# A change to a kernel

A Trainium2 kernel in raw Bass. Each change is traced through the code before it is run; then its result is given, and at the end why.

## The inputs

From the reference program:

~~~python
D_MODEL = 1024
BATCH = 1
SEQ = 256
DEPTH = 2
DEC_BATCH = 8
DEC_SEQ = 1
PAST_LEN = 256
PAGE_SIZE = 128
NSA_HEADS = 8
NSA_GROUPS = 2
NSA_HPG = NSA_HEADS // NSA_GROUPS
HEAD_DIM = 64
SCALE = HEAD_DIM ** -0.5
CMP_LEN = 32
CMP_STRIDE = 16
CMP_HID = 2 * HEAD_DIM
SEL_LEN = 64
N_SEL = 16
WINDOW = 512
Q_BLOCK = 128
GLA_HEADS = 4
GLA_DK = D_MODEL // 4 // GLA_HEADS
GLA_DV = D_MODEL // 2 // GLA_HEADS
GLA_RANK = 16
GLA_TAU = 16.0
GLA_CHUNK = 64
D_FF = 4 * D_MODEL
N_KV_SLOTS = 4
ROPE_THETA = 10000.0
EPS = 1e-5
BIG = 1e6
DN_ALPHA = (2.0 * DEPTH) ** 0.25
DN_BETA = (8.0 * DEPTH) ** -0.25
SPLIT_SIZES = (NSA_HEADS * HEAD_DIM, 6 * NSA_GROUPS * HEAD_DIM, 3 * NSA_HEADS,
               GLA_HEADS * GLA_DK, GLA_HEADS * GLA_DK, GLA_HEADS * GLA_DV,
               GLA_RANK, GLA_HEADS * GLA_DV, 2 * D_MODEL)
SPLIT_POINTS = tuple(int(v) for v in np.cumsum(SPLIT_SIZES)[:-1])
D_IN = sum(SPLIT_SIZES)
kernel_name = 'nsa_gla_parallel_deepnorm_decode_step'
~~~

The reference program's inputs, by name, type and shape:

~~~text
x_prompt: float32 [1, 256, 1024]
x_sample: float32 [8, 1, 1024]
cache_nsa_kv: float32 [20, 2, 128, 4, 2, 64]
cache_win_kv: float32 [8, 2, 256, 2, 2, 64]
state_gla: float32 [8, 2, 4, 64, 128]
page_table: int32 [8, 2]
ln_in_g: float32 [1024]
ln_in_b: float32 [1024]
w_in: float32 [2, 1024, 4904]
cmp_k_pe: float32 [2, 32, 64]
cmp_k_w1: float32 [2, 2048, 128]
cmp_k_w2: float32 [2, 128, 64]
cmp_v_pe: float32 [2, 32, 64]
cmp_v_w1: float32 [2, 2048, 128]
cmp_v_w2: float32 [2, 128, 64]
gla_w_a2: float32 [2, 16, 256]
gla_b_a: float32 [2, 256]
gla_norm_g: float32 [2, 128]
w_nsa_up: float32 [2, 512, 1024]
w_gla_up: float32 [2, 512, 1024]
w_out: float32 [2, 1024, 1024]
ln1_g: float32 [2, 1024]
ln1_b: float32 [2, 1024]
mlp_w1: float32 [2, 1024, 4096]
mlp_w2: float32 [2, 4096, 1024]
ln2_g: float32 [2, 1024]
ln2_b: float32 [2, 1024]
~~~

## The kernel

This version passes the check below. Parts that the changes do not touch are left out, as marked.

~~~python
from contextlib import ExitStack
import concourse.bass as bass
from concourse import mybir
F32 = mybir.dt.float32
F32R = mybir.dt.float32r
I32 = mybir.dt.int32
ALU = mybir.AluOpType
ACT = mybir.ActivationFunctionType
AX = mybir.AxisListType.X
D = 1024
KD = D // 128
SEQ, NS = 256, 8
NT = SEQ + NS
# ... lines 14 to 33 left out
C_ID, C_ONE, C_ROT, C_CAUS, C_TRI, C_MID, C_AFT, C_GM = (128 * i for i in range(8))
# ... lines 35 to 41 left out
C_N = C_EPS + 1
V_L1G, V_L1B, V_L2G, V_L2B, V_GN, V_PEK, V_PEV, V_N = 0, 8, 16, 24, 32, 33, 49, 65
class Banks:
    def __init__(self, plan, ready, done, banks):
        self.plan, self.ready, self.done, self.banks = plan, ready, done, banks
# ... lines 47 to 49 left out
    def bank(self, name):
        return self.banks[self.at[name] % 2]
    def filled(self, l, name):
        return l * self.total + (self.at[name] + 1)
    def emptied(self, l, name):
        return l * self.total + (self.at[name] + 3)
# ... lines 56 to 66 left out
def build(nc, A, O):
# ... lines 68 to 79 left out
    t_plan = (["vec", "rope4", "rope5"] + sum([[f"rope{i}", f"kvt{i}"] for i in range(4)], []) + ["kvt4", "kvt5"]
# ... lines 81 to 83 left out
              + ["pt10", "pt11", "U10", "SU2"] + ["pt12", "pt13", "U11", "SU3"] + ["pt14", "pt15", "gost"])
# ... lines 85 to 87 left out
    with ExitStack() as ctx:
# ... lines 89 to 117 left out
        cst = sb("cst", [128, C_N])
        ident, ones = cst[:, C_ID:C_ID + 128], cst[:, C_ONE:C_ONE + 128]
        epsc = cst[:, C_EPS:C_EPS + 1]
        ptab = sb("ptab", [1, 16], I32)
        hT = sb("hT", [128, KD, NT])
# ... lines 123 to 199 left out
        qe, qm, km = (tmp(256).rearrange("p (h n) -> p h n", h=2) for _ in range(3))
# ... lines 201 to 210 left out
        tb = Banks(t_plan, sem("tr_ready"), sem("tr_done"), [pb("tr0"), pb("tr1")])
# ... lines 212 to 230 left out
        dve_link = Steps(sem("dve_link"), 0)
        act_link = Steps(sem("act_link"), 0)
        DVE_LINKS, ACT_LINKS = LINKS
        dve_link.per, act_link.per = DVE_LINKS, ACT_LINKS
# ... lines 235 to 305 left out
        def _(sp):
            sp.dma_start(cst[:, 0:C_ROT], A["consts"][:, 0:C_ROT]).then_inc(const_in, 16)
# ... lines 308 to 311 left out
            sp.dma_start(cst[:, C_ROT:C_N], A["consts"][:, C_ROT:C_N]).then_inc(tables_in, 16)
# ... lines 313 to 394 left out
        def _(pool):
# ... lines 396 to 410 left out
            with pool.Fori(0, LAYERS) as l:
# ... lines 412 to 462 left out
                def chunk_sums(i, res):
                    for c in range(1, KD):
                        for n, (dst, src, sem_, v) in enumerate(((sumx, hT, res.sem, res.at(l, c + 1)), (sumq, sq, ln_sq.sem, ln_sq.at(l, 8 * i + c + 1)))):
# ... lines 466 to 478 left out
        def _(pe):
            mm = nc.tensor.matmul
            pe.wait_ge(const_in, 16)
            pe.wait_ge(x_in, 64)
            def tr(out, in_, p0, np_):
                return nc.tensor.transpose(out, in_, cst[p0:p0 + np_, C_ID + p0:C_ID + p0 + np_])
# ... lines 485 to 497 left out
            mm(sc.banks[0][:, 0:NT], ones, sq[:, 0, :], start=True, stop=True).then_inc(ini["sum"], 1)
            pe.wait_ge(ini["add"], 6)
            mm(sc.banks[1][:, 0:NT], ones, sq[:, 0, :], start=True, stop=True).then_inc(ini["var"], 1)
            pe.wait_ge(tables_in, 16)
            with pe.Fori(0, LAYERS) as l:
                def wait(sem_, value):
                    pe.wait_ge(sem_, value)
                    pe.sem_inc(pe_passed, 1)
                def take(bk, name):
                    wait(bk.done, bk.free(l, name))
                    return bk.bank(name)
                def chunk(name, w, n, mv, k0=0, kn=KD, free=True, first=True, last=True, m=128):
                    bank = acc.bank(name)
                    if free:
                        pe.wait_ge(acc.done, acc.free(l, name))
                    for k in range(kn):
                        ins = mm(bank[0:m, 0:NT], w(k, n), mv(k), start=(first and k == 0), stop=(last and k == kn - 1))
# ... lines 515 to 522 left out
                hk = lambda k: hT[:, k, :]
                w = tile_in(T_Q)
                for k in range(KD):
                    pe.wait_ge(h_ready.sem, h_ready.at(l, k + 1))
                    for n in range(2):
                        if k == 0:
                            pe.wait_ge(acc.done, acc.free(l, f"q{n}"))
                        ins = mm(acc.bank(f"q{n}")[:, 0:NT], w(k, n), hk(k), start=(k == 0), stop=(k == KD - 1))
# ... lines 531 to 541 left out
                def split_chunk(name, w, n, hi, lo, k0=0, kn=KD, first=True, last=True):
                    bank = acc.bank(name)
                    if first:
                        wait(acc.done, acc.free(l, name))
                    for k in range(kn):
                        mm(bank[:, 0:NT], w[0](k0 + k, n), hi(k0 + k), start=(first and k == 0), stop=False)
                        mm(bank[:, 0:NT], w[0](k0 + k, n), lo(k0 + k), start=False, stop=False)
                        ins = mm(bank[:, 0:NT], w[1](k0 + k, n), hi(k0 + k), start=False, stop=(last and k == kn - 1))
# ... lines 550 to 552 left out
                def split_pair(names, w, hi, lo, wait_k):
                    banks = [take(acc, name) for name in names]
                    for k in range(KD):
                        wait_k(k)
                        for n in range(2):
                            o = banks[n][:, 0:NT]
                            mm(o, w[0](k, n), hi(k), start=(k == 0), stop=False)
                            mm(o, w[0](k, n), lo(k), start=False, stop=False)
                            ins = mm(o, w[1](k, n), hi(k), start=False, stop=(k == KD - 1))
# ... lines 562 to 570 left out
                def small_part(i):
                    if i == 0:
                        wait(wsm_in.sem, wsm_in.at(l, 32))
                    chunk("small", lambda k, n: wsm[:, 2 * i + k, :], 0, lambda k: hT[:, 2 * i + k, :], kn=2, free=(i == 0), first=(i == 0), last=(i == 3), m=56)
# ... lines 575 to 577 left out
                def rotate(i):
# ... lines 579 to 581 left out
                    mm(b[:, 0:NT], cst[:, C_ROT:C_ROT + 128], src, start=True, stop=True).then_inc(tb.ready, 1)
# ... lines 583 to 603 left out
                for s in range(NS):
# ... lines 605 to 621 left out
                    for br in range(2):
                        ins = mm(sc.bank(f"ssc{br}")[0:64, 0:NKEY], Qz[:, 1, s, :], kTs[:, s % 2, br, :], start=(s == 0), stop=(s == NS - 1))
# ... lines 624 to 639 left out
                for j, name in enumerate(("hidk", "hidv")):
# ... lines 641 to 644 left out
                    for lp in range(16):
                        wk = w[:, 128 * lp:128 * lp + 128]
                        rows = cmpT[:, j].rearrange("p g s (e c) -> p (g s) e c", e=8)[:, :, lp % 8, lp // 8:lp // 8 + NWIN]
                        mm(b[:, 0:270], wk, rows, start=(lp == 0), stop=(lp == 15))
                    wait(pe_sum.sem, pe_sum.at(l, j + 1))
                    mm(b[:, 272:273], pacc[:, j, :], ones[:, 0:1], start=True, stop=True).then_inc(sc.ready, 1)
# ... lines 651 to 657 left out
                for g in range(2):
                    ins = mm(b[64 * g:64 * g + 64, 0:135], w2[:, 0, :], hx[:, 0, 135 * g:135 * g + 135], start=True, stop=True)
                ins.then_inc(tb.ready, 1)
                wait(hid_g.sem, hid_g.at(l, 2))
                for i in range(3):
                    b = take(tb, f"vcmp{i}")
                    for s in range(4 * i, min(4 * i + 4, 9)):
                        for g in range(2):
                            o0 = (s - 4 * i) * 128 + 64 * g
                            ins = mm(b[0:NWIN, o0:o0 + 64], hx[:, 1, 135 * g + 15 * s:135 * g + 15 * s + 15], w2[:, 1, :],
                                     start=True, stop=True)
                    ins.then_inc(tb.ready, 1)
                for t in range(2):
                    wait(tb.done, tb.emptied(l, "kcmp"))
                    for g in range(GROUPS):
                        b = take(sc, f"csc{t}{g}")
                        for c in range(4):
                            ins = mm(b[:, 15 * c:15 * c + 15], qT[64 * g:64 * g + 64, c, 128 * t:128 * t + 128],
# ... lines 676 to 678 left out
                for s in range(NS):
                    ins = mm(b[0:64, 0:NWIN], Qz[:, 0, s, :], kc[:, 15 * s:15 * s + 15], start=(s == 0), stop=(s == NS - 1))
                ins.then_inc(sc.ready, 1)
                def scores(p):
                    t, c = p // 4, p % 4
                    bs = [take(sc, f"sc{2 * p + g}") for g in range(2)]
                    for br in range(2):
                        for g in range(2):
                            ins = mm(bs[g][:, 256 * br:256 * br + 128 * (t + 1)], qR[64 * g:64 * g + 64, c, 128 * t:128 * t + 128],
# ... lines 688 to 699 left out
                def values(p):
# ... lines 701 to 704 left out
                    for g in range(2):
                        mm(o[g], vc[:, 8, 64 * g:64 * g + 64], PTc[:, 4 * g + c, :], start=True, stop=False)
                    for br in range(2):
                        for kb in range(t + 1):
                            for g in range(2):
                                c0 = (3 + 2 * br) * 128 + 64 * g
                                end = br == 1 and kb == t
                                ins = mm(o[g], kvtok[:, kb, c0:c0 + 64], PT[:, g, br * (t + 1) + kb, :], start=False, stop=end)
# ... lines 713 to 720 left out
                def sample_probs():
# ... lines 722 to 728 left out
                    for br in range(2):
                        ins = mm(b[0:8, 64 * br:64 * br + 64], An[:, br, :], cst[0:64, C_ID:C_ID + 64], start=True, stop=True)
                    ins.then_inc(tb.ready, 1)
                def sample_values():
# ... lines 733 to 736 left out
                    for a in range(2):
                        quads = [(4 * a + j, b[32 * j:32 * j + 32, 128 * a:128 * a + 128]) for j in range(4)]
                        for br in range(2):
                            c0 = (3 + 2 * br) * 128
                            for s, o in quads:
                                mm(o, Pnflat[:, 64 * br + 8 * s:64 * br + 8 * s + 32], kvtok[0:8, 2, c0:c0 + 128], start=(br == 0), stop=False, skip_group_check=True)
                        for n in range(4):
                            for s, o in quads:
                                mm(o, PTflat[:, 64 * n + 8 * s:64 * n + 8 * s + 32], Vs[:, n // 2, s, n % 2, :], start=False, stop=False, skip_group_check=True)
                        for s, o in quads:
                            ins = mm(o, PTcs[:, 8 * s:8 * s + 32], vc[:, s, :], start=False, stop=True, skip_group_check=True)
# ... lines 748 to 754 left out
                def log_decays():
                    b = take(tb, "la01")
                    wait(acc.done, acc.emptied(l, "small"))
                    for g in range(2):
                        ins = mm(b[:, 256 * g:256 * g + 256], small[0:RANK + 1, 128 * g:128 * g + 128], wa2[:, :], start=True, stop=True)
                    ins.then_inc(tb.ready, 1)
                    b = take(tb, "la2")
                    mm(b[0:NS, 0:256], small[0:RANK + 1, SEQ:NT], wa2[:, :], start=True, stop=True).then_inc(tb.ready, 1)
# ... lines 763 to 768 left out
                def head_squares(i):
# ... lines 770 to 772 left out
                    mm(b[:, 0:n], ones, osq[:, 0:n], start=True, stop=True).then_inc(sc.ready, 1)
                def decays(t):
                    b = take(sc, f"gB{t}")
                    for hp in range(2):
                        ins = mm(b[:, 256 * hp:256 * hp + 256], xla[:, t, 128 * hp:128 * hp + 128], cst[:, C_TRI:C_TRI + 256], start=True, stop=True)
                    ins.then_inc(sc.ready, 1)
                    b = take(tb, f"aft{t}")
                    mm(b[:, 0:256], cst[:, C_AFT:C_AFT + 128], xla[:, t, :], start=True, stop=True).then_inc(tb.ready, 1)
                def gla_scores(t):
                    wait(g_q.sem, g_q.at(l, t + 1))
                    for h2 in range(2):
                        b = take(tb, f"gA{t}{h2}")
                        for hp in range(2):
                            ins = mm(b[:, 128 * hp:128 * hp + 128], km[64 * h2:64 * h2 + 64, hp, :], qm[64 * h2:64 * h2 + 64, hp, :], start=True, stop=True)
                        ins.then_inc(tb.ready, 1)
                def gla_update(t, ch):
                    b = take(tb, f"U{t}{ch}")
                    for hp in range(2):
                        for h2 in range(2):
                            h = 2 * hp + h2
                            ins = mm(b[64 * h2:64 * h2 + 64, 128 * hp:128 * hp + 128], kd[64 * ch:64 * ch + 64, 64 * h:64 * h + 64],
                                     gltok[64 * ch:64 * ch + 64, t, 256 + 128 * h:384 + 128 * h], start=True, stop=True)
                    ins.then_inc(tb.ready, 1)
                def gla_values(t):
                    bs = [take(ob, f"go{t}{h2}") for h2 in range(2)]
                    wait(tb.done, tb.emptied(l, f"gA{t}1"))
                    for h2 in range(2):
                        for hp in range(2):
                            h = 2 * hp + h2
                            mm(bs[h2][:, 128 * hp:128 * hp + 128], gltok[:, t, 256 + 128 * h:384 + 128 * h], gAs[:, h, :],
                               start=(hp == 0), stop=False, skip_group_check=True)
                    for ch in range(2):
# ... lines 805 to 808 left out
                        for h2 in range(2):
                            for hp in range(2):
                                c0 = 128 * hp + 64 * ch
                                ins = mm(bs[h2][:, c0:c0 + 64], Sp[64 * h2:64 * h2 + 64, (k - 1) % 2, hp, :],
                                         qe[64 * h2:64 * h2 + 64, hp, 64 * ch:64 * ch + 64],
                                         start=False, stop=(ch == 1 and hp == 1), skip_group_check=True)
                            if ch == 1:
                                ins.then_inc(ob.ready, 1)
                def sample_update(i):
                    wait(kz_d.sem, kz_d.at(l, i + 1))
                    b = take(tb, f"SU{i}")
                    for a in range(2):
                        for hp in range(2):
                            for h2 in range(2):
                                h, c0 = 2 * hp + h2, 256 * a + 128 * hp
                                ins = mm(b[64 * h2:64 * h2 + 64, c0:c0 + 128], kz[:, a, 64 * h:64 * h + 64],
                                         gltok[0:NS, 2, 256 + 128 * h:384 + 128 * h], start=True, stop=True)
                    ins.then_inc(tb.ready, 1)
                def sample_output():
                    wait(qs_d.sem, qs_d.at(l, 1))
                    wait(tb.done, tb.emptied(l, "SU3"))
                    b = take(ob, "gos")
                    for a in range(2):
                        for hp in range(2):
                            c0 = 256 * a + 128 * hp
                            for j in range(4):
                                s = 4 * a + j
                                ins = mm(b[32 * j:32 * j + 32, c0:c0 + 128], qsflat[:, 2 * (NS * hp + s):2 * (NS * hp + s) + 32], Sst[:, s, hp, :], start=True, stop=True)
                    ins.then_inc(ob.ready, 1)
                def sample_output_tr():
                    wait(ob.done, ob.emptied(l, "gos"))
                    b = take(tb, "gost")
                    for n in range(4):
                        ins = tr(b[:, 128 * n:128 * n + 128], go_sb[:, 128 * n:128 * n + 128], 0, 128)
                    ins.then_inc(tb.ready, 1)
                for k in range(9):
                    if k < 8:
                        scores(k)
                    if k == 5:
                        compressed_tr(1)
                    if k >= 1:
                        prob_tr(2 * k - 2)
                        prob_tr(2 * k - 1)
                    if 2 * k + 2 < 16:
                        gate_chunk(2 * k + 2)
                    if 1 <= k < 8:
                        values(k - 1)
                    if k == 0:
                        log_decays()
                        compressed_tr(0)
                    elif k == 1:
                        sample_probs()
                        sample_decays()
                        decays(0)
                    elif k == 2:
                        gla_scores(0)
                    elif k == 3:
                        sample_values()
                        gla_update(0, 0)
                        gla_update(0, 1)
                    elif k == 4:
                        gla_values(0)
                        sample_rows_tr()
                        decays(1)
                    elif k == 5:
                        head_squares(0)
                        gla_scores(1)
                    elif k == 6:
                        gla_update(1, 0)
                    elif k == 7:
                        gla_values(1)
                        gla_update(1, 1)
                    elif k == 8:
                        head_squares(1)
                        sample_output()
                        values(7)
                        sample_output_tr()
                    if k in updates_at:
                        sample_update(updates_at[k])
                    if 2 * k + 3 < 16:
                        gate_chunk(2 * k + 3)
                head_squares(2)
                wait(ob.done, ob.emptied(l, "o7"))
                wait(og_d.sem, og_d.at(l, 3))
                w = tile_in(T_UP)
                for n in range(2):
                    chunk(f"up{2 * n}", w, n, lambda k: onT[:, k, :], kn=4)
                    chunk(f"up{2 * n + 1}", lambda k, n: w(4 + k, n), n, lambda k: ogT[:, k, :], kn=4)
                wait(u_lo_d.sem, u_lo_d.at(l, 2))
                for i in range(1, 4):
                    w = split_in(T_UP + i)
                    for n in range(2):
                        for a in range(2):
                            split_chunk(f"up{4 * i + 2 * n + a}", w, n, lambda k: u_hi[:, k, :], lambda k: u_lo[:, k, :], k0=4 * a, kn=4)
                def norm_sums(i):
                    for n, (name, src) in enumerate((("m", sumx), ("v", sumq))):
# ... lines 905 to 910 stand in the diff
                    if i == 0:
                        split_pair(["out0", "out1"], w, hi, lo, lambda k: wait(m_lo_d.sem, m_lo_d.at(l, k + 1)))
                        continue
                    for n in range(2):
                        split_chunk(f"out{2 * i + n}", w, n, hi, lo)
                norm_sums(0)
                for i in range(16):
                    w = split_in(T_M1 + i)
                    hi, lo = (lambda k: h_hi[:, k, :]), (lambda k: h_lo[:, k, :])
                    if i == 0:
                        split_pair(["m1_0", "m1_1"], w, hi, lo, lambda k: wait(h_lo_d.sem, h_lo_d.at(l, k + 1)))
                        continue
                    for n in range(2):
                        split_chunk(f"m1_{2 * i + n}", w, n, hi, lo)
                for cg in range(4):
                    for kg in range(4):
                        w = split_in(T_M2 + 4 * cg + kg)
                        if cg == 0:
                            wait(hid_lo_d.sem, hid_lo_d.at(l, 8 * kg + 8))
                        for n in range(2):
                            ins = split_chunk(f"m2_{2 * cg + n}", w, n, lambda k: hid_hi[:, 8 * kg + k, :], lambda k: hid_lo[:, 8 * kg + k, :],
                                              first=(kg == 0), last=(kg == 3))
                        if kg < 3:
                            ins.then_inc(m2_part.sem, 1)
                norm_sums(1)
            pe.wait_ge(h_ready.sem, LAYERS * 16 + 8)
            for n in range(6):
                g, half = n // 2, n % 2
                c0, m = TG[g]
                if n >= 2:
                    pe.wait_ge(ini["trc"], 6 + n)
                for c in range(4):
                    ins = tr(tb.banks[n % 2][0:m, 128 * c:128 * c + 128], hT[:, 4 * half + c, c0:c0 + m], 0, 128)
                ins.then_inc(ini["tr"], 1)
        @block.scalar
        def _(act):
            A_ = nc.scalar.activation
            act.preload_act_table_set("natural_log_exp_and_others")
            act.sem_inc(acc.done, 2)
            act.sem_inc(sc.done, 2)
            act.sem_inc(ob.done, 2)
            act.wait_ge(ini["sum"], 1)
            A_(mu, sc.banks[0][:, 0:NT], ACT.Copy, scale=1.0 / D).then_inc(ini["mu"], 1)
            act.wait_ge(ini["cen"], 1)
            A_(sq[:, 0:4, :], hT[:, 0:4, :], ACT.Square).then_inc(ini["sq"], 1)
            act.wait_ge(ini["cen"], 2)
            A_(sq[:, 4:8, :], hT[:, 4:8, :], ACT.Square).then_inc(ini["sq"], 1)
            act.wait_ge(tables_in, 16)
            act.wait_ge(ini["var"], 1)
            A_(rs, sc.banks[1][:, 0:NT], ACT.Ln, scale=1.0 / D, bias=epsc).then_inc(ini["rs"], 1)
            act.wait_ge(ini["rs"], 1)
            A_(rs, rs, ACT.Exp, scale=-0.5).then_inc(ini["rs"], 1)
            for c in range(KD):
                act.wait_ge(ini["cen"], c + 3)
                A_(hT[:, c, :], hT[:, c, :], ACT.Identity, bias=lv[:, 8 + c:9 + c]).then_inc(h_ready.sem, 1)
            with act.Fori(0, LAYERS) as l:
                links = [0]
                def link(ins):
                    links[0] += 1
                    ins.then_inc(act_link.sem, 1)
                    act.wait_ge(act_link.sem, act_link.at(l, links[0]))
                def evac(name, dst, func=ACT.Copy, m=128, **kw):
                    act.wait_ge(acc.ready, acc.filled(l, name))
                    A_(dst, acc.bank(name)[0:m, 0:NT], func, **kw).then_inc(acc.done, 1)
                def split_hi(t, halves=(0, 1)):
                    if 0 in halves:
                        s, per, v = landed(t)
                        if split_no(t) >= 2 and t not in (SPLIT_B, SPLIT_B + 1):
                            act.wait_ge(*tile_used(l, t - 2))
                        act.wait_ge(s, l * per + v)
                    for a in halves:
                        A_(whi[split_no(t) % 2][:, 4 * a:4 * a + 4, :],
                           wt[t % RING][:, 1024 * a:1024 * a + 1024].rearrange("p (k n) -> p k n", k=4), ACT.Copy).then_inc(w_hi.sem, 1)
                act.wait_ge(h_ready.sem, h_ready.at(l, 8))
                for a in range(2):
                    A_(x_hi[:, 4 * a:4 * a + 4, :], hT[:, 4 * a:4 * a + 4, :], ACT.Copy).then_inc(x_hi_d.sem, 1)
                split_hi(1)
                split_hi(2)
                chunks = ([(f"q{i}", qT[:, i, :]) for i in range(4)] + [(f"kv{i}", kvT[:, i, :]) for i in range(6)]
                          + [(f"gla{i}", glT[:, i, :]) for i in range(4)])
# ... lines 991 to 996 left out
                link(A_(small[0:RANK, :], acc.bank("small")[0:RANK, 0:NT], ACT.Copy))
                A_(gateT[:, :], acc.bank("small")[32:56, 0:NT], ACT.Copy).then_inc(acc.done, 1)
                for s in range(NS):
# ... lines 1000 to 1003 left out
                    else:
                        i = s - 4
                        act.wait_ge(acc.ready, acc.filled(l, f"gr{i}"))
                        link(A_(gre[:, i, :], acc.bank(f"gr{i}")[:, 0:NT], ACT.Exp, scale=-1.0))
                        A_(grT[:, i, :], acc.bank(f"gr{i}")[:, 0:NT], ACT.Copy).then_inc(acc.done, 1)
                act.wait_ge(s_max.sem, s_max.at(l, 1))
                for br in range(2):
                    A_(P64[:, br, :], sc.bank(f"ssc{br}")[0:64, 0:NKEY], ACT.Exp, scale=SCALE, bias=s64[:, 3 + br:4 + br],
# ... lines 1012 to 1017 left out
                for j, name in enumerate(("hidk", "hidv")):
                    act.wait_ge(sc.ready, sc.filled(l, name))
                    b = sc.bank(name)
# ... lines 1021 to 1032 left out
                for t in range(2):
                    for g in range(GROUPS):
                        act.wait_ge(sc.ready, sc.filled(l, f"csc{t}{g}"))
                        A_(CS[:, t, 4 * g:4 * g + 4, :], sc.bank(f"csc{t}{g}")[:, 0:60].rearrange("p (h k) -> p h k", h=4), ACT.Copy).then_inc(sc.done, 1)
# ... lines 1037 to 1040 left out
                A_(C64[:, :], sc.bank("ssc2")[0:64, 0:NWIN], ACT.Exp, scale=SCALE, bias=s64[:, 5:6],
                   accum_out=s64[:, 8:9]).then_inc(sc.done, 1)
                def unit_exp(u):
# ... lines 1044 to 1047 left out
                    b = sc.bank(f"sc{u}")
# ... lines 1049 to 1052 left out
                def sample_values():
                    act.wait_ge(ob.ready, ob.filled(l, "so"))
                    A_(so_sb, ob.bank("so")[:, 0:256].rearrange("p (a n) -> p a n", a=2), ACT.Copy).then_inc(ob.done, 1)
                def sample_outputs():
                    act.wait_ge(ob.ready, ob.filled(l, "gos"))
                    A_(go_sb, ob.bank("gos")[:, :], ACT.Copy).then_inc(ob.done, 1)
# ... lines 1059 to 1063 left out
                def decays(t):
# ... lines 1065 to 1068 left out
                    B = sc.bank(f"gB{t}")[:, :].rearrange("p (h m n) -> p h m n", h=2, m=2)
# ... lines 1070 to 1075 left out
                def rms_squares(i):
# ... lines 1077 to 1080 left out
                    if i == 2:
                        act.wait_ge(tb.done, tb.emptied(l, "gost"))
                        A_(osq[:, 0:n].rearrange("p (h s) -> p h s", h=4), ogT[:, :, c0:c0 + m], ACT.Square).then_inc(r_sq.sem, 1)
                        return
                    for h2 in range(2):
                        name = f"go{i}{h2}"
                        act.wait_ge(ob.ready, ob.filled(l, name))
                        o = ob.bank(name)[:, 0:n // 2].rearrange("p (h t) -> p h t", h=2)
# ... lines 1089 to 1094 left out
                def rms_scale(i):
# ... lines 1096 to 1099 left out
                    A_(rr[:, 0:n], sc.bank(f"rms{i}")[:, 0:n], ACT.Ln, scale=1.0 / DV, bias=epsc).then_inc(sc.done, 1)
                    act.wait_ge(sc.done, sc.emptied(l, f"rms{i}"))
                    A_(rr[:, 0:n], rr[:, 0:n], ACT.Exp, scale=-0.5).then_inc(r_rs.sem, 1)
                def pair_out(p):
                    act.wait_ge(ob.ready, ob.filled(l, f"o{p}"))
                    A_(onT[:, p % 4, 128 * (p // 4):128 * (p // 4) + 128], ob.bank(f"o{p}")[:, 0:128], ACT.Copy).then_inc(ob.done, 1)
# ... lines 1106 to 1159 left out
                def square(i, res, c):
                    act.wait_ge(res.sem, res.at(l, c + 1))
                    A_(sq[:, c, :], hT[:, c, :], ACT.Square).then_inc(ln_sq.sem, 1)
                def norm(i, vb):
                    act.wait_ge(sc.ready, sc.filled(l, f"ln{i + 1}m"))
                    A_(mu, sc.bank(f"ln{i + 1}m")[:, 0:NT], ACT.Copy, scale=1.0 / D).then_inc(sc.done, 1)
                    act.wait_ge(sc.ready, sc.filled(l, f"ln{i + 1}v"))
                    A_(rs, sc.bank(f"ln{i + 1}v")[:, 0:NT], ACT.Copy, scale=1.0 / D).then_inc(sc.done, 1)
# ... lines 1168 to 1170 left out
                    for c in range(KD):
                        act.wait_ge(ln_sc.sem, ln_sc.at(l, 8 * i + c + 1))
                        A_(hT[:, c, :], hT[:, c, :], ACT.Identity, bias=lv[:, vb + c:vb + c + 1]).then_inc(h_ready.sem, 1)
                        if i == 0:
                            act.wait_ge(h_ready.sem, h_ready.at(l, 9 + c))
                            A_(h_hi[:, c, :], hT[:, c, :], ACT.Copy).then_inc(h_hi_d.sem, 1)
# ... lines 1177 to 1209 left out
        def _(dve):
# ... lines 1211 to 1213 left out
            for n in range(6):
# ... lines 1215 to 1217 left out
                V.tensor_copy(hT[:, 4 * half:4 * half + 4, c0:c0 + m],
# ... lines 1219 to 1229 left out
            add_chunks(hT, 0)
            dve.wait_ge(ini["mu"], 1)
            for c in (0, 4):
                V.tensor_tensor(hT[:, c:c + 4, :], hT[:, c:c + 4, :], bc(mu, 4), ALU.subtract).then_inc(ini["cen"], 1)
# ... lines 1234 to 1237 left out
            for c in range(KD):
                V.scalar_tensor_tensor(hT[:, c, :], hT[:, c, :], lv[:, c:c + 1], rs, ALU.mult, ALU.mult).then_inc(ini["cen"], 1)
            with dve.Fori(0, LAYERS) as l:
# ... lines 1241 to 1245 left out
                def tr_in(name):
                    dve.wait_ge(tb.ready, tb.filled(l, name))
                    return tb.bank(name)
# ... lines 1249 to 1253 left out
                for a in range(2):
                    dve.wait_ge(x_hi_d.sem, x_hi_d.at(l, a + 1))
                    V.tensor_tensor(x_lo[:, 4 * a:4 * a + 4, :], hT[:, 4 * a:4 * a + 4, :], x_hi[:, 4 * a:4 * a + 4, :], ALU.subtract).then_inc(x_lo_d.sem, 1)
# ... lines 1257 to 1261 left out
                cos, sin = cst[:, C_COS:C_COS + NT], cst[:, C_SIN:C_SIN + NT]
# ... lines 1263 to 1335 left out
                for br in range(2):
                    dve.wait_ge(sc.ready, sc.filled(l, f"ssc{br}"))
                    link(V.tensor_reduce(s64[:, br:br + 1], sc.bank(f"ssc{br}")[0:64, 0:NKEY], AX, ALU.max))
# ... lines 1339 to 1376 left out
                for t in range(2):
                    S = CS[:, t, :, :]
                    add = cst[:, C_CADD + 15 * t:C_CADD + 15 * t + 15][:, None, :].to_broadcast([128, 4, NWIN])
# ... lines 1380 to 1387 left out
                for t in range(2):
                    S = CS[:, t, :, :]
                    dve.wait_ge(c_exp.sem, c_exp.at(l, t + 1))
                    live = cst[:, C_C01 + 15 * t:C_C01 + 15 * t + 15][:, None, :].to_broadcast([128, 8, NWIN])
# ... lines 1392 to 1398 left out
                link(V.tensor_reduce(s64[:, 2:3], sc.bank("ssc2")[0:64, 0:NWIN], AX, ALU.max))
                V.tensor_scalar(s64[:, 5:6], s64[:, 2:3], -SCALE, None, ALU.mult).then_inc(s_cmax.sem, 1)
                def unit_max(u):
                    t = u // 8
                    dve.wait_ge(sc.ready, sc.filled(l, f"sc{u}"))
                    b = sc.bank(f"sc{u}")[:, :].rearrange("p (r k) -> p r k", r=2)
                    diag = b[:, :, 128 * t:128 * t + 128]
                    mask = cst[:, C_CAUS:C_CAUS + 128][:, None, :].to_broadcast([128, 2, 128])
# ... lines 1407 to 1430 left out
                def sample_probs():
# ... lines 1432 to 1440 left out
                    link(V.tensor_scalar(An[:, 0, :], cst[0:64, C_M8:C_M8 + 8], P64[:, 0, PAST:NKEY], None, ALU.mult))
                    V.tensor_scalar(An[:, 1, :], cst[0:64, C_M8:C_M8 + 8], P64[:, 1, PAST:NKEY], None, ALU.mult).then_inc(s_anew.sem, 1)
# ... lines 1443 to 1456 left out
                def sample_keys(i):
                    for a in range(2):
                        s = 2 * i + a
                        ins = V.tensor_scalar(kz[:, a, :], gltok[0:NS, 2, 0:256], cst[0:NS, C_KD + s:C_KD + s + 1], None, ALU.mult)
# ... lines 1461 to 1487 left out
                def gla_scores_in(t):
                    for h2 in range(2):
                        b = tr_in(f"gA{t}{h2}")
                        V.tensor_tensor(gAs[:, h2:4:2, :], b[:, 0:256].rearrange("p (h t) -> p h t", h=2),
                                        cst[:, C_GM:C_GM + 128][:, None, :].to_broadcast([128, 2, 128]), ALU.mult).then_inc(tb.done, 1)
# ... lines 1493 to 1509 left out
                def sample_outputs_in():
                    b = tr_in("gost")
# ... lines 1512 to 1605 left out
                def residual(name, res, i):
                    dve.wait_ge(acc.done, acc.emptied(l, f"{name}{i}"))
                    V.scalar_tensor_tensor(hT[:, i, :], hT[:, i, :], ALPHA, yb[:, i % 2, :], ALU.mult, ALU.add).then_inc(res.sem, 1)
                def norm(i, vg, res):
# ... lines 1610 to 1615 left out
                    for c in range(KD + 2):
                        if c in (0, 4):
                            link(V.tensor_tensor(hT[:, c:c + 4, :], hT[:, c:c + 4, :], bc(mu, 4), ALU.subtract))
                        if c == 0:
                            dve.wait_ge(ln_rs.sem, ln_rs.at(l, i + 1))
                        if c < KD:
                            V.scalar_tensor_tensor(hT[:, c, :], hT[:, c, :], lv[:, vg + c:vg + c + 1], rs, ALU.mult, ALU.mult).then_inc(ln_sc.sem, 1)
                        if i == 0 and c >= 2:
                            dve.wait_ge(h_hi_d.sem, h_hi_d.at(l, c - 1))
                            V.tensor_tensor(h_lo[:, c - 2, :], hT[:, c - 2, :], h_hi[:, c - 2, :], ALU.subtract).then_inc(h_lo_d.sem, 1)
# ... lines 1626 to 1690 left out
def kernel(**inputs):
# ... lines 1692 to 1701 left out
    return tuple(r.results[0][f"out_{n}"] for n, _ in OUTS)
~~~

## The check

Each version is built for the chip and then run in the instruction-level simulator with its race detector on. The run must end, and the outputs must be finite and agree with the reference within bounds. A version can fail by a data race, a semaphore race, a deadlock, NaN or inf, wrong values, a read of memory that it has not written, or a refusal by the build. The simulator fills memory that was never written with NaN and refuses most reads of bytes that still belong to an earlier tile.

## Change 1, to the kernel above

~~~diff
--- before.py
+++ after.py
@@ -905,6 +905,10 @@
                         b = take(sc, f"ln{i + 1}{name}")
                         wait(ln_sum.sem, ln_sum.at(l, 14 * i + 13 + n))
                         mm(b[:, 0:NT], ones, src, start=True, stop=True).then_inc(sc.ready, 1)
+                    spare = tb.bank("gost")
+                    wait(tb.done, tb.emptied(l, "gost"))
+                    for _ in range(9):
+                        mm(spare[:, 0:NT], ones, hT[:, 0, :], start=True, stop=True, skip_group_check=True)
                 for i in range(4):
                     w = split_in(T_OUT + i)
                     hi, lo = (lambda k: m_hi[:, k, :]), (lambda k: m_lo[:, k, :])
~~~

### Trace

1. The diff has one hunk, inside `norm_sums(i)` on the PE, after its `for n` loop. It names `spare = tb.bank("gost")` (a tr PSUM bank), adds `wait(tb.done, tb.emptied(l, "gost"))`, then nine matmuls writing `spare[:, 0:NT]` from stationary `ones` and moving `hT[:, 0, :]`. None of the nine carries a `then_inc`. `norm_sums` runs twice per layer, as `norm_sums(0)` and `norm_sums(1)`.

2. Shapes and dtypes. NT = 256 + 8 = 264, so the output is 264 fp32 = 1056 bytes per partition, inside a 2 KiB bank. `ones` is a 128x128 slice of `cst`, and `hT[:, 0, :]` is [128, 264]. The closing transposes already pair `hT` as data with an identity from `cst`, both from `sb` with the default dtype. The operands are in SBUF and the output is in PSUM, which is legal for the PE. Each is `start=True, stop=True`, so it overwrites and no accumulation is left open.

3. Is the spare bank still in use by another engine? "gost" is the last name in `t_plan`. `emptied` is `l * total + at + 3`: two initial credits plus at + 1 evacuations. Meeting it means the DVE has finished reading gost, and earlier tb names come before it in the same count. The next tb writer is the PE itself, in the next layer's "vec" or in the closing `tr`. The Trainium skill's TensorE page states that MATMULs start and complete in program order, so those later writes land after the nine. A later reader waits for `tb.ready`, or after the closing `tr` for `ini["tr"]`, from a later PE instruction. The PSUM side is ordered.

4. Can the new wait block? ACT waits on the same value in `rms_squares(2)`, whose result feeds the PE's `og_d` wait before T_UP. By `norm_sums(0)` the value has been reached, and the second call finds it met. The helper also does `pe.sem_inc(pe_passed, 1)`, adding two per layer. Any waiter on `pe_passed` would be in lines left out, so nothing is concluded there.

5. Who wrote `hT[:, 0, :]` before this read? `residual` on the DVE writes hT chunks and increments `res.sem`. The pool's `chunk_sums` waits on `res` and the PE waits on `ln_sum` at 14*i + 13 + n before each sum. The printed chain puts the residual writes before the sums, though the pool lines that finish it are only partly shown.

6. Who writes `hT[:, 0, :]` next? DVE `norm`, at c == 0: `link(V.tensor_tensor(hT[:, c:c + 4, :], hT[:, c:c + 4, :], bc(mu, 4), ALU.subtract))`, covering chunks 0 to 3. Then `V.scalar_tensor_tensor(hT[:, c, :], ...)` scales chunk 0, and ACT writes it with `Identity` after `ln_sc`. What can those be waiting for from the PE? The sums give `sc.ready`, incremented once by the m matmul and once by the v matmul. ACT `norm` waits for `filled(ln1m)`, writes `mu` and increments `sc.done`. Every such PE increment precedes the nine matmuls.

7. Could a later PE signal hold the DVE back? After `norm_sums(0)` the PE enters the T_M1 loop. With i == 0, `split_pair` waits on `h_lo_d`, which DVE `norm` increments only after it has subtracted, scaled and formed h_lo. A DVE wait on any increment from the T_M1 matmuls would be circular, so none can exist in a passing kernel. DVE waits at lines 1610 to 1615 are unseen, but the nine matmuls raise nothing. The only increment in the added block is the sequencer `pe_passed` before them, so it cannot mark them complete.

8. By hand, layer 0, i = 0: the m sum completes and sc.ready rises; ACT copies mu; the v sum completes and sc.ready rises. The PE issues dummies 1 to 9, each streaming 264 columns of `hT[:, 0, :]`. Once mu is ready, the DVE may subtract in place on those bytes. At dummy 5, say, the DVE subtract, its scale, or ACT's bias write may all be live. This is a read against writes on two engines, with no edge between them.

9. The same holds for i = 1 and for layer 1: `norm(1)` rewrites chunk 0 after sums whose signals precede the dummies. Before the original change point the PE read only `sumx` and `sumq` here, never `hT`, so the old ordering gave this read no protection.

10. Ranking. Results in `spare` are never read, so values would stay correct, and the build has no visible objection. The unordered read of `hT[:, 0, :]` against DVE `norm` exists in the first layer on every schedule. The forecast is that the race detector reports it first; any unseen `pe_passed` accounting ranks behind.

Verdict before the run: it fails with a data race (chance of passing: 5 in 100).

### Result

The version failed with a data race.

~~~text
RaceCondition: Single-core race (core 0)
WRITE(hT) without proper synchronization with prior op READ(hT) which is PE instruction #1433, but this WRITE is only synchronized with PE instructions through #1424.
Prior Instruction I-4005 :  PE Matmult out=[dt.float32@tr0_set:[[512, 128], [1, 264]]] in=[dt.float32@hT_set:[[2112, 128], [1, 264]], dt.float32@cst_set+128:[[1629, 128], [1, 128]]] start_tensor_calc=True stop_tensor_calc=True tile_size=(128, 128) tile_position=(0, 0) 
Current Instruction I-9289 : DVE TensorTensor out=[dt.float32@hT_set:[[2112, 128], [1, 1056]]] in=[dt.float32@hT_set:[[2112, 128], [1, 1056]], dt.float32@onT_set+528:[[1056, 128], [0, 4], [1, 264]]] op=AluOpType.subtract  update:S[dve_link]++1
~~~

## Trying a fix

Steps 6 and 8 found it: I-9289 is the DVE subtract of 1056 columns, I-4005 a dummy's 264-column hT read. #1433 minus #1424 fits the nine unsignalled matmuls. A repair needs a moving operand that nothing rewrites; cst qualifies. Step 4's two extra pe_passed increments might disturb accounting, if lines left out wait on it.

~~~diff
--- before.py
+++ after.py
@@ -907,7 +907,7 @@
                         mm(b[:, 0:NT], ones, src, start=True, stop=True).then_inc(sc.ready, 1)
                     spare = tb.bank("gost")
-                    wait(tb.done, tb.emptied(l, "gost"))
+                    pe.wait_ge(tb.done, tb.emptied(l, "gost"))
                     for _ in range(9):
-                        mm(spare[:, 0:NT], ones, hT[:, 0, :], start=True, stop=True, skip_group_check=True)
+                        mm(spare[:, 0:NT], ones, cst[:, 0:NT], start=True, stop=True, skip_group_check=True)
                 for i in range(4):
                     w = split_in(T_OUT + i)
~~~

All 264 columns of cst are loaded before the PE loop, after waits on const_in and tables_in, so the nine reads should meet no later write. The plain wait keeps the PSUM order and leaves pe_passed at its passing count. Later tb.done increments follow later PE tb.ready signals, so that wait should not race. The remaining risk is an unseen cst writer or a left-out user of the tr bank. Chance of passing: 90 in 100.

The patched version passed the check.

The run confirms that the two edits together pass; the patched version was not run on a chip. Reading `cst` cures the race and keeps all nine matmuls. "A repair needs a moving operand that nothing rewrites" is too strong: a signal on the ninth matmul, awaited by the DVE before its subtract, would order the `hT` read too. That `pe_passed` accounting was disturbed is a guess at left-out lines; no message names it, and `pe.wait_ge` was not tested alone.

## Why change 1 failed

The deciding rule, from the message, is that a write must be ordered after an earlier read by another engine. The overview page of the Trainium skill also calls unsynchronized concurrent access to the same memory a real hazard. Before the change the PE read only `sumx`, `sumq` and the constant `ones` at this place, so the two `sc.ready` increments covered all its reads here.

On a chip the order is equally missing, but the late reads feed only `spare`, which is overwritten before anyone reads it, so no output should suffer (not run).

The trace in hindsight. Steps 6 and 8 decided it. In step 8, "Once mu is ready, the DVE may subtract" rests on DVE lines left out; the message's #1424, nine before #1433, fits a subtract that is ordered after the v sum as well. Step 9 leaves the stationary operand `ones` out of the old reads. Step 5 leaned on pool lines only partly printed, and step 7 partly on unseen DVE waits; its circularity argument holds for chunk 0, which is rewritten before the first `h_lo_d` increment. The dtype in step 2 was inferred, and the message prints float32 for all operands. The doubt in step 4, two extra `pe_passed` increments per layer, stays open in the runs shown, because the patched version no longer makes them. The PSUM ordering of step 3 is borne out in the simulator, since the patched version still writes the same bank behind a wait for the same count.

To carry over. When instructions are added to an engine after its last one that increments a semaphore, check who next writes each operand they read; a write on another engine that is released only by that earlier increment is not ordered after the new reads.
